# A change to a kernel

A Trainium2 kernel in raw Bass. Each change is traced through the code before it is run; then its result is given, and at the end why.

## The inputs

From the reference program:

~~~python
D_MODEL = 1024
BATCH = 1
SEQ = 2048
DEPTH = 1
DEC_BATCH = 8
DEC_SEQ = 16
PAST_LEN = 1024
CHUNK = 64
Q_BLOCK = 128
HD = 64
FOX_HEADS = 8
FOX_WIDTH = FOX_HEADS * HD
DIFF_HEADS = 4
DIFF_WIDTH = DIFF_HEADS * 2 * HD
N_BUCKETS = 32
MAX_DISTANCE = 128
NORM_EPS = 1e-6
SCALE = HD ** -0.5
NEG_INF = -1e30
_SIZES = (FOX_WIDTH, FOX_WIDTH, FOX_WIDTH, FOX_WIDTH, FOX_HEADS,
          DIFF_WIDTH, DIFF_WIDTH, DIFF_WIDTH, DIFF_WIDTH, D_MODEL, D_MODEL)
IN_WIDTH = sum(_SIZES)
SPLIT_POINTS = tuple(sum(_SIZES[:i + 1]) for i in range(len(_SIZES) - 1))
kernel_name = "fox_diffattn_gated_hybrid_stream_step"
_drawn_inputs = setup_inputs
def setup_inputs(seed: int = 0) -> dict:
    key = jax.random.key(seed)
    ks = jax.random.split(key, 24)
    nrm = lambda k, shape, s=1.0: jax.random.normal(k, shape, jnp.float32) * s
    return {
        "x_prompt": nrm(ks[0], (BATCH, SEQ, D_MODEL)),
        "x_sample": nrm(ks[1], (DEC_BATCH, DEC_SEQ, D_MODEL)),
        "cache_fox_k": nrm(ks[2], (DEPTH, DEC_BATCH, PAST_LEN, FOX_HEADS, HD)),
        "cache_fox_v": nrm(ks[3], (DEPTH, DEC_BATCH, PAST_LEN, FOX_HEADS, HD)),
        "cache_fox_logf": jax.nn.log_sigmoid(3.0 + nrm(ks[4], (DEPTH, DEC_BATCH, PAST_LEN, FOX_HEADS))),
        "cache_diff_k": nrm(ks[5], (DEPTH, DEC_BATCH, PAST_LEN, DIFF_HEADS, 2, HD)),
        "cache_diff_v": nrm(ks[6], (DEPTH, DEC_BATCH, PAST_LEN, DIFF_HEADS, 2 * HD)),
        "norm_in_g": 1.0 + nrm(ks[7], (DEPTH, D_MODEL), 0.05),
        "w_in": nrm(ks[8], (DEPTH, D_MODEL, IN_WIDTH), D_MODEL ** -0.5),
        "b_forget": 3.0 + nrm(ks[9], (DEPTH, FOX_HEADS), 0.5),
        "lambda_q1": nrm(ks[10], (DEPTH, HD), 0.1),
        "lambda_k1": nrm(ks[11], (DEPTH, HD), 0.1),
        "lambda_q2": nrm(ks[12], (DEPTH, HD), 0.1),
        "lambda_k2": nrm(ks[13], (DEPTH, HD), 0.1),
        "subln_g": 1.0 + nrm(ks[14], (DEPTH, 2 * HD), 0.05),
        "w_up_fox": nrm(ks[15], (DEPTH, FOX_WIDTH, D_MODEL), FOX_WIDTH ** -0.5),
        "w_up_diff": nrm(ks[16], (DEPTH, DIFF_WIDTH, D_MODEL), DIFF_WIDTH ** -0.5),
        "w_o": nrm(ks[17], (DEPTH, D_MODEL, D_MODEL), D_MODEL ** -0.5),
        "rel_bias": nrm(ks[18], (N_BUCKETS, DIFF_HEADS), 0.5),
        "final_norm_g": 1.0 + nrm(ks[19], (D_MODEL,), 0.05),
    }
def setup_inputs(seed=0):
    import zlib
    import numpy as np
    out = dict(_drawn_inputs(seed))
    spreads = {}
    factors = {'cache_fox_logf': 4.818, 'lambda_q1': 8.0, 'lambda_q2': 3.144, 'subln_g': 4.587}
    for name, (base, spread) in spreads.items():
        noise = np.random.default_rng([zlib.crc32(name.encode()), seed]).standard_normal(out[name].shape)
        drawn = base * np.exp(spread * noise) if base else spread * noise
        out[name] = __import__('jax').numpy.asarray(drawn.astype(out[name].dtype))
    for name, factor in factors.items():
        out[name] = (out[name] * factor).astype(out[name].dtype)
    return out
~~~

## The kernel

This version passes the check below. Parts that the changes do not touch are left out, as marked.

~~~python
import collections
import itertools
import math
from contextlib import ExitStack
import numpy as np
import concourse.bass as bass
from concourse import mybir
F32 = mybir.dt.float32
F32R = mybir.dt.float32r
BF16 = mybir.dt.bfloat16
ALU = mybir.AluOpType
ACT = mybir.ActivationFunctionType
# ... lines 13 to 20 left out
P = 128
# ... lines 22 to 26 left out
def wait(eng, sem, value, passed):
    eng.wait_ge(sem, value)
    if not isinstance(value, int):
        eng.sem_inc(passed, 1)
class Scope:
    def __init__(self, nc, ctx, prefix, keep):
        self.nc, self.ctx, self.prefix, self.keep = nc, ctx, prefix, keep
    def sb(self, name, shape, dt=F32):
        return self.ctx.enter_context(self.nc.sbuf_tensor(self.prefix + name, shape, dt))
    def ps(self, name, shape, dt=F32):
        return self.ctx.enter_context(self.nc.psum_tensor(self.prefix + name, shape, dt))
    def sem(self, name):
        sem = self.nc.alloc_semaphore(name=self.prefix + name)
        self.keep.append(sem)
        return sem
# ... lines 42 to 53 left out
def project(nc, d, keep, link):
    s = Scope(nc, None, "p_", keep)
    KT, KEYS, SEQS = KEY_TILES_S, PAST + DEC_SEQ, 4
    with ExitStack() as first:
# ... lines 58 to 63 left out
        add = r_.sb("add", [P, KEYS])
# ... lines 65 to 97 left out
        ev = s.sb("ev", [P, 2, PASS_COLS[1]])
# ... lines 99 to 134 left out
    stored = [s.sem(f"stored{i}") for i in range(2)]
# ... lines 136 to 145 left out
    v_inverted, v_summed, rows_made, merged, o_made, o_stored = (s.sem(n) for n in (
        "v_inverted", "v_summed", "rows_made", "merged", "o_made", "o_stored"))
# ... lines 148 to 243 left out
        elif ev_[0] in ("H", "T", "K", "E") or ev_[:1] + ev_[2:] == ("F", 4):
# ... lines 245 to 284 left out
    def sync(sp):
        for ev_ in EVENTS:
# ... lines 287 to 307 left out
            elif what == "S":
# ... lines 309 to 311 left out
                if kind in "zg":
                    sp.wait_ge(taken["act"], taken_at[last_chunk(g)])
                    dst = d[kind + "T"]
                    sp.dma_start(dst[ft, :, prompt_cols(p)], ev[:, g % 2, 0:n_p]).then_inc(stored[g % 2], 16)
                    if p == 0:
                        sp.dma_start(dst[ft, :, SEQ:TOKENS], ev[:, g % 2, n_p:n_p + P]).then_inc(stored[g % 2], 16)
                elif kind in "qk":
                    sp.wait_ge(taken[evictor(g)], taken_at[last_chunk(g)])
                    if p == 0:
                        sp.dma_start(d[kind + "T"][ft, :, SEQ:TOKENS], ev[:, g % 2, n_p:n_p + P]).then_inc(stored[g % 2], 16)
# ... lines 322 to 390 left out
            elif what == "U":
                n = ev_[1]
                ft, g, diff = unit(n)
                if n == 0:
# ... lines 395 to 400 left out
                    for i in range(2):
                        sp.wait_ge(stored[i], max(stored_at[g0] for g0 in stored_at if g0 < NT and g0 % 2 == i))
# ... lines 403 to 420 left out
                for b in range(SEQS):
                    for m in range(2):
                        r = b * 32 + m * DEC_SEQ
                        if diff:
                            sp.dma_start(add[r:r + DEC_SEQ, 0:P + DEC_SEQ], d["bandS"][ft - 4]).then_inc(small_in, 16)
                        else:
                            row = (g * SEQS + b) * FOX_HEADS + ft * 2 + m
                            sp.dma_start(add[r:r + DEC_SEQ, :], d["nckS"][row:row + 1, :].to_broadcast([DEC_SEQ, KEYS])).then_inc(small_in, 16)
# ... lines 429 to 440 left out
            elif what == "G":
                n = ev_[1]
                ft, g, _ = unit(n)
                sp.wait_ge(o_made, n + 1)
# ... lines 445 to 447 left out
        for n in range(2):
            sp.wait_ge(stored[n], n_stored[n])
# ... lines 450 to 460 left out
    def quiet(eng):
        eng.wait_ge(o_stored, 16 * UNITS)
        eng.wait_ge(nck_stored, 32)
    def evict(eng, g, c):
        kind = kind_of(g)
        if c == 0 and kind != "f" and g >= 2:
            before = kind_of(g - 2)
            if before != "f" and stored_at[g - 2]:
                eng.wait_ge(stored[g % 2], stored_at[g - 2])
            if before in "qk":
                eng.wait_ge(split_lo_made, split_at[g - 2])
            if before in "kv":
                eng.wait_ge(turned, turn_at["T", g - 2, len(groups(g - 2)) - 1] + 1)
        eng.wait_ge(summed, acc_at[g, c] + 1)
# ... lines 475 to 482 left out
        elif kind == "f":
            last = nc.vector.tensor_scalar(fl[pass_of(g)][:, at:at + n], src[0:FOX_HEADS], bias, None, ALU.add)
# ... lines 485 to 487 left out
    def gpsimd(pool):
        for ev_ in EVENTS:
            if ev_[0] == "R":
# ... lines 491 to 497 left out
                nc.gpsimd.tensor_scalar(ev_hi[:, 0:n_p], src, 1.0, 1.0, ALU.mult, ALU.mult).then_inc(split_hi_made, 1)
# ... lines 499 to 506 left out
    def scalar(act):
        nc.scalar.preload_act_table_set("sqrt_and_friends")
        act.wait_ge(eps_set, 2)
        for ev_ in EVENTS:
            what = ev_[0]
            if what == "W":
# ... lines 513 to 516 left out
                nc.scalar.copy(w_hi[g % 2][:], raw[:, g % 2]).then_inc(hi_made, 1)
            elif what == "N":
# ... lines 519 to 522 left out
                nc.scalar.activation(xn[:, t % 2, :], x[:, t % 3, :], ACT.Square, scale=D_MODEL ** -0.5,
# ... lines 524 to 526 left out
            elif what == "H":
# ... lines 528 to 536 left out
                nc.scalar.copy(h_hi[p][:, 4 * half:4 * half + 4, cols],
# ... lines 538 to 540 left out
            elif what == "F":
                p, step = ev_[1:]
                if step == 0:
# ... lines 544 to 546 left out
                    nc.scalar.activation(ex[p][:], ax[p][:], ACT.Exp, scale=-1.0).then_inc(f_act, 1)
                elif step == 2:
                    act.wait_ge(f_dve, p * 5 + 3)
                    nc.scalar.activation(ax[p][:], u[p][:], ACT.Ln).then_inc(f_act, 1)
# ... lines 551 to 555 left out
            elif what == "U" and ev_[1] == 0:
                act.wait_ge(set_made, 6)
                nc.scalar.activation(coef[:, 2:3], coef[:, 0:1], ACT.Exp).then_inc(set_made, 1)
                nc.scalar.activation(coef[:, 3:4], coef[:, 1:2], ACT.Exp).then_inc(set_made, 1)
            elif what == "Q":
# ... lines 561 to 565 left out
                nc.scalar.activation(e_s[:], tab[:, 0:KEYS], ACT.Exp, bias=s_stat[:, 0:1], accum_out=s_stat[:, 1:2]).then_inc(weighed, 1)
            elif what == "C1":
                act.wait_ge(past_turned, 2)
                nc.scalar.copy(line[:, 0:PAST], tab[0:BH, 0:PAST]).then_inc(line_made, 1)
    def vector(dve):
# ... lines 571 to 573 left out
        for ev_ in EVENTS:
# ... lines 575 to 579 left out
            elif what == "N":
                t = ev_[1]
                dve.wait_ge(rooted, t + 1)
                nc.vector.reciprocal(rstd[:, t:t + 1], root[:, t:t + 1]).then_inc(inverted, 1)
                dve.wait_ge(inverted, t + 1)
                nc.vector.scalar_tensor_tensor(xn[:, t % 2, :], x[:, t % 3, :], rstd[:, t:t + 1], gain[:],
                                               ALU.mult, ALU.mult).then_inc(scaled, 1)
# ... lines 587 to 608 left out
            elif what == "F":
                p, step = ev_[1:]
                k = p * 5
                if step == 1:
                    dve.wait_ge(f_act, p * 3 + 2)
                    nc.vector.tensor_scalar(u[p][:], ex[p][:], 1.0, None, ALU.add).then_inc(f_dve, 1)
                    dve.wait_ge(f_dve, k + 1)
                    nc.vector.tensor_scalar(dd[p][:], u[p][:], -1.0, None, ALU.add).then_inc(f_dve, 1)
                    dve.wait_ge(f_dve, k + 2)
                    nc.vector.tensor_tensor(dd[p][:], ex[p][:], dd[p][:], ALU.subtract).then_inc(f_dve, 1)
                elif step == 3:
                    dve.wait_ge(f_act, p * 3 + 3)
                    nc.vector.tensor_tensor(dd[p][:], dd[p][:], ax[p][:], ALU.add).then_inc(f_dve, 1)
# ... lines 622 to 639 left out
            elif what == "C1":
# ... lines 641 to 644 left out
                nc.vector.tensor_tensor_scan(cumS[:], one[0:BH].to_broadcast([BH, PAST + DEC_SEQ]), line[:], 0.0,
                                             ALU.mult, ALU.subtract).then_inc(line_made, 2)
# ... lines 647 to 668 left out
            elif what == "U" and ev_[1] == 0:
# ... lines 670 to 676 left out
                for i in range(2):
                    nc.vector.tensor_tensor_reduce(out=lam_prod[:, i, :], in0=lam_in[:, 2 * i, :], in1=lam_in[:, 2 * i + 1, :],
                                                   scale=1.0, scalar=0.0, op0=ALU.mult, op1=ALU.add,
# ... lines 680 to 683 left out
                nc.vector.tensor_scalar(coef[:, 5:6], coef[:, 4:5], -LAMBDA_INIT - 1.0, None, ALU.add).then_inc(set_made, 1)
                dve.wait_ge(set_made, 10)
                nc.vector.tensor_scalar(coef[:, 6:7], sel[:, 3 * HD:3 * HD + 1], coef[:, 5:6], 1.0, ALU.mult, ALU.add).then_inc(set_made, 1)
# ... lines 687 to 692 left out
            elif what == "Q":
# ... lines 694 to 696 left out
                if not diff:
                    tail = add[:, PAST:KEYS]
                    nc.vector.tensor_tensor(tail, tail, causal, ALU.add).then_inc(added, 1)
# ... lines 700 to 702 left out
                term = add[:, 0:P + DEC_SEQ] if diff else add[:]
                nc.vector.tensor_tensor(cut, cut, term, ALU.add).then_inc(added, 1)
# ... lines 705 to 714 left out
            elif what == "PV":
# ... lines 716 to 718 left out
                nc.vector.reciprocal(s_stat[:, 2:3], s_stat[:, 1:2]).then_inc(v_inverted, 1)
# ... lines 720 to 723 left out
                nc.vector.tensor_scalar(o_rows[:], tab[:, OP:OP + P], s_stat[:, 2:3], coef[:, 6:7] if diff else coef[:, 7:8],
                                        ALU.mult, ALU.mult).then_inc(rows_made, 1)
            elif what == "G":
# ... lines 727 to 730 left out
                nc.vector.tensor_copy(o_s[:], tab[:, OP + P:OP + P + HD]).then_inc(o_made, 1)
            elif what == "C3":
                dve.wait_ge(lfT_in, 16)
                nc.vector.tensor_tensor_scan(cum[:], one[0:FOX_HEADS].to_broadcast([FOX_HEADS, SEQ]), lfT[:], 0.0,
                                             ALU.mult, ALU.subtract).then_inc(cum_step, 1)
# ... lines 736 to 739 left out
    def tensor(pe):
# ... lines 741 to 746 left out
        for ev_ in EVENTS:
# ... lines 748 to 789 left out
            elif what == "ATT":
                if ev_[1] == ("I", 3):
                    pe.wait_ge(o_made, UNITS)
# ... lines 793 to 815 left out
            elif what == "E":
# ... lines 817 to 820 left out
                if h < 2:
                    for t in range(4):
                        kt = h * 4 + t
                        last = nc.tensor.transpose(out[:, t * P:(t + 1) * P], e_s[:, kt * P:(kt + 1) * P], ident[:])
# ... lines 825 to 827 left out
            elif what == "PV":
# ... lines 829 to 831 left out
                if n:
                    pe.wait_ge(rows_made, n)
                    pe.wait_ge(o_made, n)
                for kt in range(KT + 1):
                    for b in range(SEQS):
                        v = v_raw[:, b, kt, :] if kt < KT else v_new[:, b, :]
                        last = nc.tensor.matmul(tab[b * 32:b * 32 + 32, OP:OP + P], eT[:, kt, b * 32:b * 32 + 32], v,
                                                start=(kt == 0), stop=(kt == KT))
# ... lines 840 to 871 left out
def merge(nc, d, keep, link):
# ... lines 873 to 883 left out
    with ExitStack() as space:
# ... lines 885 to 903 left out
        O0 = [s.ps(f"O{j}", [P, 512]) for j in range(2)]
# ... lines 905 to 956 left out
    def events():
# ... lines 958 to 964 left out
        for c in range(CH):
# ... lines 966 to 994 left out
            for n, (tt, h) in enumerate(slots):
                out.append(("O", c, tt, h))
# ... lines 997 to 1081 left out
    def gpsimd(pool, events):
        for ev_ in events:
# ... lines 1084 to 1087 left out
            elif ev_[0] == "W":
                n = ev_[1]
                if n < NH:
                    pool.wait_ge(raw_in[n % STAGED], 16)
                    nc.gpsimd.tensor_scalar(up_part(up_hi, n), staged(n), 1.0, 1.0, ALU.mult, ALU.mult).then_inc(up_hi_pool, 1)
# ... lines 1093 to 1113 left out
    def scalar(act, events):
        for ev_ in events:
            what = ev_[0]
            if what == "W" and ev_[1] >= NH:
# ... lines 1118 to 1121 left out
                nc.scalar.copy(up_part(up_hi, n), staged(n)).then_inc(up_hi_made, 1)
            elif what == "WO":
# ... lines 1124 to 1126 left out
                nc.scalar.copy(wo_hi[:, k, h * 512:h * 512 + 512], wo_slot(n)).then_inc(wo_hi_made, 1)
# ... lines 1128 to 1136 left out
            elif what == "MN":
# ... lines 1138 to 1141 left out
                nc.scalar.activation(bank, bank, ACT.Ln, bias=eps).then_inc(logged, 1)
                act.wait_ge(logged, g + 1)
                nc.scalar.activation(bank, bank, ACT.Exp, scale=-0.5).then_inc(rooted, 1)
            elif what == "Y":
# ... lines 1146 to 1149 left out
                nc.scalar.copy(y_hi[:, ft_of(j), 0:width(c)], t[:, j % 2, 0:width(c)]).then_inc(y_hi_made, 1)
            elif what == "M":
# ... lines 1152 to 1155 left out
                nc.scalar.copy(m_hi[:, dt, 0:width(c)], t[:, dt % 2, 0:width(c)]).then_inc(m_hi_made, 1)
            elif what == "RA":
# ... lines 1158 to 1162 left out
                nc.scalar.activation(banks_of[tt][h][:], x[:, r % 2, h * 512:h * 512 + 512], ACT.Square, scale=D_MODEL ** -0.5,
                                     accum_out=row_col(r, h)).then_inc(squared, 1)
            elif what == "RB":
                r = row_at[ev_[1:]]
                act.wait_ge(row_step, 4 * r + 1)
                nc.scalar.activation(row_col(r, 3), row_col(r, 2), ACT.Ln).then_inc(row_act, 1)
# ... lines 1169 to 1171 left out
                nc.scalar.activation(row_col(r, 4), row_col(r, 3), ACT.Exp, scale=-0.5).then_inc(row_act, 1)
    def vector(dve, events):
        for ev_ in events:
            what = ev_[0]
            if what == "SQ" and ev_[1:] == (0, 0):
                dve.wait_ge(const_in, 16)
                nc.vector.tensor_scalar(gcol, gcol, 1.0 - LAMBDA_INIT, None, ALU.mult).then_inc(gcol_set, 1)
# ... lines 1179 to 1186 left out
            elif what == "Y":
# ... lines 1188 to 1195 left out
                if kind == "d":
                    g = c * N_DIFF + k
                    dve.wait_ge(rooted, g + 1)
                    nc.vector.scalar_tensor_tensor(y, od[:, k, 0:width(c)], gcol, mean[k % 2][:, 0:width(c)],
                                                   ALU.mult, ALU.mult).then_inc(normed, 1)
# ... lines 1201 to 1203 left out
                nc.vector.tensor_tensor(y, o, z, ALU.mult).then_inc(y_made, 1)
# ... lines 1205 to 1209 left out
            elif what == "M":
# ... lines 1211 to 1219 left out
                nc.vector.tensor_tensor(gb, gb, U[dt % 2][1][:, 0:width(c)], ALU.mult)
                nc.vector.tensor_tensor(a, ga, U[dt % 2][0][:, 0:width(c)], ALU.mult).then_inc(gated, 1)
                dve.wait_ge(gated, n)
                nc.vector.tensor_tensor(a, a, gb, ALU.add).then_inc(mixed, 1)
# ... lines 1224 to 1230 left out
            elif what == "RA":
# ... lines 1232 to 1236 left out
                nc.vector.tensor_tensor(x[:, r % 2, cut], x[:, r % 2, cut], banks_of[tt][h][:], ALU.add).then_inc(res_made, 1)
            elif what == "RB":
                r = row_at[ev_[1:]]
                dve.wait_ge(squared, 2 * r + 2)
                nc.vector.tensor_scalar(row_col(r, 2), row_col(r, 0), row_col(r, 1), EPS, ALU.add, ALU.add).then_inc(row_step, 1)
            elif what == "RC":
# ... lines 1243 to 1246 left out
                nc.vector.tensor_scalar(nt, row_col(r, 2), inv, inv, ALU.mult, ALU.mult).then_inc(row_step, 1)
                dve.wait_ge(row_step, 4 * r + 2)
                nc.vector.tensor_scalar(nt, nt, -0.5, 1.5, ALU.mult, ALU.add).then_inc(row_step, 1)
                dve.wait_ge(row_step, 4 * r + 3)
                nc.vector.tensor_scalar(inv, inv, nt, None, ALU.mult).then_inc(row_step, 1)
                dve.wait_ge(row_step, 4 * r + 4)
                nc.vector.scalar_tensor_tensor(x[:, r % 2, :], x[:, r % 2, :], inv, gain[:], ALU.mult,
                                               ALU.mult).then_inc(out_made, 1)
    def tensor(pe, events):
        for ev_ in events:
# ... lines 1257 to 1289 left out
            elif what == "O":
# ... lines 1291 to 1312 left out
def relative_buckets():
# ... lines 1314 to 1321 left out
    table[bucket, np.arange(REL)] += 1
    table[nb - 1] -= 1
    return np.stack([table, table[:, ::-1]], axis=1).copy()
QUERIES = 4 * P
BLOCKS = SEQ // QUERIES
CHUNK_KEYS = 1024
def prompt_attention(nc, d, keep, link):
    s = Scope(nc, None, "a_", keep)
    MAPS = 2
    FT = 8
    pair_of = lambda f: f // 2 + 4 * (f % 2)
    ROW_C = HD + 2
    E_SLOTS, W_SLOTS = 6, 3
    with ExitStack() as space:
        s.ctx = space
        maps = [[[s.sb(f"{n}_0{m}", [P, SEQ], F32R) for m in range(MAPS)] for n in ("q1", "k1", "q2", "k2")]]
    yield
    with ExitStack() as space:
        s.ctx = space
        with ExitStack() as small:
            s.ctx = small
            with ExitStack() as early:
                lam_prod = Scope(nc, early, "a_", keep).sb("lam_prod", [P, 2, HD])
            nmax, total = s.sb("nmax", [P, 2, 2, 8]), s.sb("total", [P, 2, 2, 8])
            nm, gap, log_sum, const = (s.sb(n, [P, 2, 8]) for n in ("nm", "gap", "log_sum", "const"))
            scaled_sum = s.sb("scaled_sum", [P, 2, 8])
            c_hi, c_lo = s.sb("c_hi", [8, P], F32R), s.sb("c_lo", [8, P], F32R)
            ident, ident16 = s.sb("ident", [P, P]), s.sb("ident16", [P, P], BF16)
            lam_in, lam = s.sb("lam_in", [P, 4, HD]), s.sb("lam", [P, 8])
            causal = s.sb("causal", [P, 1, P], BF16)
            v = [s.sb("v0", [P, PROMPT_TILES, P])]
# ... lines 1353 to 1358 stand in the diff
        q1, k1, q2, k2 = ([maps[f][n] for f in range(2)] for n in range(4))
        e = s.sb("e", [P, E_SLOTS, MAPS, QUERIES])
        w = s.sb("w", [P, W_SLOTS, QUERIES])
        o = s.sb("o", [P, 2, QUERIES])
        v.append(s.sb("v1", [P, PROMPT_TILES, P]))
        band = s.sb("band", [P, 2, 3, BAND], BF16)
        sa = [s.ps(f"sa{i}", [P, CHUNK_KEYS]) for i in range(2)]
        cT = s.ps("cT", [P, 512])
        op = s.ps("op", [P, QUERIES])
        sb_ = [s.ps(f"sb{m}", [P, QUERIES]) for m in range(MAPS)]
    yield
    maps_in = [[s.sem(f"maps_in{f}{m}") for m in range(MAPS)] for f in range(2)]
    side_in, v_in = ([s.sem(f"{n}{f}") for f in range(2)] for n in ("side_in", "v_in"))
    const_in, const_set = s.sem("const_in"), s.sem("const_set")
    ones_set, causal_set = [s.sem(f"ones_set{f}") for f in range(2)], s.sem("causal_set")
    a_scored, a_maxed, a_summed = s.sem("a_scored"), s.sem("a_maxed"), s.sem("a_summed")
    f_dve, f_act, c_turned = s.sem("f_dve"), s.sem("f_act"), s.sem("c_turned")
# ... lines 1376 to 1382 stand in the diff
    A_UNITS = []
    B_UNITS = []
    for b in range(NB):
        Q = b % BLOCKS
        for t in range(4):
            for m in range(MAPS):
                for c in range(1 + Q // 2):
                    A_UNITS.append((b, m, t, c))
        B_UNITS += [(b, kt) for kt in range(4 * Q + 4)]
    NA, NU = len(A_UNITS), len(B_UNITS)
    NUF = NU // FT
    is_diff = lambda b: b // BLOCKS % 2 == 1
    n_sums = list(itertools.accumulate([0] + [is_diff(a[0]) for a in A_UNITS]))
    n_added = list(itertools.accumulate([0] + [not is_diff(b) and kt > 0 for b, kt in B_UNITS]))
    n_total = list(itertools.accumulate([0] + [not is_diff(b) for b in range(NB)]))
    on_edge = lambda b, kt: not is_diff(b) and kt >= 4 * (b % BLOCKS)
    n_edge = list(itertools.accumulate([0] + [on_edge(b, kt) for b, kt in B_UNITS]))
    n_diff = list(itertools.accumulate([0] + [is_diff(b) for b, kt in B_UNITS]))
    a_width = lambda a: min(CHUNK_KEYS, (4 * (a[0] % BLOCKS) + a[2] + 1) * P - CHUNK_KEYS * a[3])
    a_first = {b: min(i for i, a in enumerate(A_UNITS) if a[0] == b) for b in range(NB)}
    a_last = {b: max(i for i, a in enumerate(A_UNITS) if a[0] == b) for b in range(NB)}
    b_first = {b: min(i for i, u in enumerate(B_UNITS) if u[0] == b) for b in range(NB)}
    b_last = {b: max(i for i, u in enumerate(B_UNITS) if u[0] == b) for b in range(NB)}
    two = lambda b: b % BLOCKS >= 2
    dve_at, act_at = {}, {}
    for b in range(NB):
        for step in ((["min", "gap", "scale", "add"] if is_diff(b) else ["min"]) if two(b) else []) + ["const", "hi", "lo"]:
            dve_at[b, step] = len(dve_at) + 1
        for step in ((["exp"] if two(b) else []) + ["ln"] if is_diff(b) else []):
            act_at[b, step] = len(act_at) + 1
    def side_total(f):
# ... lines 1414 to 1419 left out
    def events():
# ... lines 1421 to 1463 left out
        def target(u):
            need = max([a_work[a_last[x] + 1] - RATE * max(0, b_first[x] - LEAD - u) for x in range(2, NB)
                        if b_first[x] - LEAD >= u] + [0])
            return next(n for n in range(NA + 1) if a_work[n] >= need)
        def multiply(u):
            b = B_UNITS[u][0]
            if u == b_last[b] and not is_diff(b):
                out.append(("SUM", b))
            out.append(("V", u))
            if u == b_last[b]:
                out.append(("O", b))
        out.append(("I", 1))
        for u in range(NU):
            b, kt = B_UNITS[u]
# ... lines 1478 to 1489 left out
            if u >= 2 and is_diff(B_UNITS[u - 2][0]):
# ... lines 1491 to 1496 left out
            if b // BLOCKS == FT - 1:
                out += [("MERGE", ev) for ev in link["merge"]["early"].get(u - b_first[NB - BLOCKS], [])]
# ... lines 1499 to 1504 left out
    bank_before = {}
    latest = {}
    for ev_ in [e_ for slot in HEAD for e_ in slot] + EVENTS:
        if ev_[0] == "SUM":
            bank_before[ev_] = latest["turn"]
            latest["sum"] = ev_[1]
        elif ev_[0] == "F" and ev_[2] == 3:
            if "sum" in latest:
                bank_before[ev_] = latest["sum"]
            latest["turn"] = ev_[1]
    def valid(u):
        b, kt = B_UNITS[u]
        return slice(max(0, kt - 4 * (b % BLOCKS)) * P, QUERIES)
# ... lines 1518 to 1526 left out
    def sync(sp, events):
# ... lines 1528 to 1544 left out
        def load_v(f):
            z = f % 2
            vsrc, col = d["diff_v_p"] if f % 2 else d["fox_v_p"], f // 2
            if f >= 2:
                sp.wait_ge(multiplied, (f - 1) * NUF)
            sp.dma_start(v[z][:], vsrc.rearrange("(t p) n -> p t n", p=P)
                         [:, :, col * P:(col + 1) * P]).then_inc(v_in[z], 16)
        def load(f):
            load_side(f)
            for m in range(MAPS):
                for n in range(6):
                    load_map(f, m, n)
            load_v(f)
        for ev in events:
            if ev == ("I", 0):
                sp.dma_start(ident[:], d["ident"]).then_inc(const_in, 16)
                for n, name in enumerate(("lambda_q1", "lambda_k1", "lambda_q2", "lambda_k2")):
                    sp.dma_start(lam_in[:, n, :], d[name].to_broadcast([P, HD])).then_inc(const_in, 16)
            elif ev[0] == "MERGE":
                link["merge"]["sync"](sp, [ev[1]])
            elif ev[0] == "LS":
                load_side(ev[1])
            elif ev[0] == "LM":
                load_map(*ev[1:])
            elif ev[0] == "LV":
                load_v(ev[1])
            elif ev == ("I", 1):
                load(1)
            elif ev[0] == "L" and ev[2] == 0:
                f = ev[1]
                sp.wait_ge(b_scored, (f - 1) * 2 * NUF)
                load(f)
# ... lines 1577 to 1583 stand in the diff
            if ev == ("I", 0):
                for m in range(MAPS):
                    nc.gpsimd.memset(k2[0][m][HD:HD + 4, :].bitcast(F32), 1.0).then_inc(ones_set[0], 1)
                    nc.gpsimd.memset(q2[0][m][HD:HD + 4, :].bitcast(F32), 1.0).then_inc(ones_set[0], 1)
                pool.wait_ge(ones_set[0], 4)
                nc.gpsimd.memset(ones[:], 1.0).then_inc(ones_made, 1)
                nc.gpsimd.memset(causal[:], 0.0).then_inc(causal_set, 1)
                pool.wait_ge(causal_set, 1)
                nc.gpsimd.affine_select(out=causal[:, 0], in_=causal[:, 0], compare_op=ALU.is_ge, fill=NEG, base=0,
                                        pattern=[[-1, P]], channel_multiplier=1).then_inc(causal_set, 1)
            elif ev == ("I", 1):
                for m in range(MAPS):
                    nc.gpsimd.memset(k2[1][m][HD:HD + 4, :].bitcast(F32), 1.0).then_inc(ones_set[1], 1)
                    nc.gpsimd.memset(q2[1][m][HD:HD + 4, :].bitcast(F32), 1.0).then_inc(ones_set[1], 1)
                pool.wait_ge(ones_set[1], 4)
                for m in range(MAPS):
# ... lines 1600 to 1605 stand in the diff
                if n_edge[u]:
                    pool.wait_ge(e_masked, n_edge[u])
                else:
                    pool.wait_ge(ones_set[1], 6)
                at = valid(u).start
                square = e[:, u % E_SLOTS, :, at:at + P]
                nc.gpsimd.affine_select(out=square, in_=square, compare_op=ALU.is_ge, fill=0.0, base=0,
                                        pattern=[[0, MAPS], [1, P]], channel_multiplier=-1).then_inc(e_masked, 1)
            elif ev[0] == "F" and ev[2] == 4:
                b = ev[1]
                f, Q = b // BLOCKS, b % BLOCKS
                pool.wait_ge(f_dve, dve_at[b, "lo"])
                for m in range(MAPS):
                    for r, part in enumerate((c_hi, c_lo)):
                        pool.dma_start(q2[f % 2][m][ROW_C + r:ROW_C + r + 1, Q * QUERIES:(Q + 1) * QUERIES].bitcast(F32),
                                     part[4 * m:4 * m + 4, :].bitcast(F32)).then_inc(c_in[b % 2], 16)
    def scalar(act, events):
        for ev in events:
            if ev == ("I", 1):
                nc.scalar.preload_act_table_set("natural_log_exp_and_others")
            elif ev[0] == "MERGE":
                link["merge"]["scalar"](act, [ev[1]])
            elif ev == ("I", 2):
                act.wait_ge(const_in, 16 * 5)
                nc.scalar.copy(ident16[:], ident[:]).then_inc(const_set, 1)
# ... lines 1631 to 1636 stand in the diff
                if b >= 2 and ev[1] == a_first[b]:
                    act.wait_ge(f_dve, dve_at[b - 2, "const"])
                col = 4 * m + t
                nc.scalar.activation(scores_of(ev[1]), scores_of(ev[1]), ACT.Exp, bias=nmax[:, b % 2, c, col:col + 1],
                                     accum_out=total[:, b % 2, c, col:col + 1]).then_inc(a_summed, 1)
            elif ev[0] == "F" and is_diff(ev[1]):
                b = ev[1]
                if ev[2] == 0 and two(b):
                    act.wait_ge(f_dve, dve_at[b, "gap"])
                    nc.scalar.activation(gap[:], gap[:], ACT.Exp).then_inc(f_act, 1)
                elif ev[2] == 1:
                    if two(b):
                        act.wait_ge(f_dve, dve_at[b, "add"])
                        src = scaled_sum[:, 0, :]
                    else:
                        act.wait_ge(a_summed, n_sums[a_last[b] + 1])
                        src = total[:, b % 2, 0, :]
                    if b:
                        act.wait_ge(f_dve, dve_at[b - 1, "const"])
                    nc.scalar.activation(log_sum[:, 0, :], src, ACT.Ln).then_inc(f_act, 1)
            elif ev[0] == "E":
                u = ev[1]
                cols = valid(u)
                for m in range(MAPS):
                    act.wait_ge(b_scored, 2 * u + m + 1)
                    if m == 0 and u >= E_SLOTS:
                        if is_diff(B_UNITS[u - E_SLOTS][0]):
                            act.wait_ge(w_made, n_diff[u - E_SLOTS + 1])
                        else:
                            act.wait_ge(multiplied, u - E_SLOTS + 1)
                            act.wait_ge(e_added, n_added[u - E_SLOTS + (2 if B_UNITS[u - E_SLOTS][1] == 0 else 1)])
                    nc.scalar.activation(e[:, u % E_SLOTS, m, cols], sb_[m][:, cols], ACT.Exp).then_inc(e_made, 1)
    def vector(dve, events):
        for ev in events:
            if ev == ("I", 2):
                dve.wait_ge(const_in, 16 * 5)
                for n in range(2):
                    nc.vector.tensor_tensor_reduce(out=lam_prod[:, n, :], in0=lam_in[:, 2 * n, :], in1=lam_in[:, 2 * n + 1, :],
                                                   scale=1.0, scalar=0.0, op0=ALU.mult, op1=ALU.add,
# ... lines 1676 to 1679 left out
                nc.vector.tensor_scalar(lam[:, 5:6], lam[:, 4:5], -LAMBDA_INIT, None, ALU.add).then_inc(const_set, 1)
# ... lines 1681 to 1690 left out
            elif ev[0] == "F":
                b, z = ev[1], ev[1] % 2
                if ev[2] == 0 and two(b):
# ... lines 1694 to 1696 left out
                    if is_diff(b):
                        nc.vector.tensor_tensor(gap[:, 0, :], nm[:, 0, :], nmax[:, z, 0, :], ALU.subtract)
                        nc.vector.tensor_tensor(gap[:, 1, :], nm[:, 0, :], nmax[:, z, 1, :], ALU.subtract).then_inc(f_dve, 1)
                elif ev[2] == 1 and two(b) and is_diff(b):
                    dve.wait_ge(f_act, act_at[b, "exp"])
                    dve.wait_ge(a_summed, n_sums[a_last[b] + 1])
                    nc.vector.tensor_tensor(gap[:], gap[:], total[:, z], ALU.mult).then_inc(f_dve, 1)
                    dve.wait_ge(f_dve, dve_at[b, "scale"])
                    nc.vector.tensor_tensor(scaled_sum[:, 0, :], gap[:, 0, :], gap[:, 1, :], ALU.add).then_inc(f_dve, 1)
                elif ev[2] == 2 and not is_diff(b):
# ... lines 1707 to 1718 left out
                elif ev[2] == 4:
# ... lines 1720 to 1722 left out
                    nc.vector.tensor_copy(c_hi[:], cT[0:8, 0:P]).then_inc(f_dve, 1)
                    dve.wait_ge(f_dve, dve_at[b, "hi"])
                    nc.vector.tensor_tensor(c_lo[:], cT[0:8, 0:P], c_hi[:].bitcast(F32), ALU.subtract).then_inc(f_dve, 1)
            elif ev[0] == "W" and is_diff(B_UNITS[ev[1]][0]):
                u = ev[1]
                cols = valid(u)
                dve.wait_ge(e_made, 2 * u + 2)
                dve.wait_ge(multiplied, u - W_SLOTS + 1)
                nc.vector.scalar_tensor_tensor(w[:, u % W_SLOTS, cols], e[:, u % E_SLOTS, 1, cols], lam[:, 5:6],
                                               e[:, u % E_SLOTS, 0, cols], ALU.mult, ALU.add).then_inc(w_made, 1)
            elif ev[0] == "R" and not is_diff(B_UNITS[ev[1]][0]) and B_UNITS[ev[1]][1] > 0:
                u = ev[1]
                b, kt = B_UNITS[u]
                cols, n = valid(u), n_total[b] % 2
                now, sum_ = e[:, u % E_SLOTS, :, cols], run[:, n, :, cols]
                dve.wait_ge(e_made, 2 * u + 2)
                if on_edge(b, kt):
                    dve.wait_ge(e_masked, n_edge[u + 1])
                if kt == 1:
                    if n_total[b] >= 2:
                        dve.wait_ge(totalled, n_total[b] - 1)
                    before = e[:, (u - 1) % E_SLOTS]
                    if cols.start:
                        nc.vector.tensor_copy(run[:, n, :, 0:cols.start], before[:, :, 0:cols.start])
                    nc.vector.tensor_tensor(sum_, before[:, :, cols], now, ALU.add).then_inc(e_added, 1)
                else:
                    dve.wait_ge(e_added, n_added[u])
                    nc.vector.tensor_tensor(sum_, sum_, now, ALU.add).then_inc(e_added, 1)
            elif ev[0] == "O":
                b = ev[1]
                if is_diff(b):
                    dve.wait_ge(multiplied, b_last[b] + 1)
# ... lines 1755 to 1770 stand in the diff
            f, tile = b // BLOCKS, 4 * (b % BLOCKS) + t
            z = f % 2
            if (b % BLOCKS, t, c) == (0, 0, 0):
                pe.wait_ge(maps_in[z][m], 96 * (f // 2 + 1))
                if m == 0:
                    pe.wait_ge(side_in[z], side_total(f))
                if f == 1:
                    pe.wait_ge(ones_set[1], 6)
            if a >= 2 and is_diff(A_UNITS[a - 2][0]):
                pe.wait_ge(a_summed, n_sums[a - 1])
            elif a >= 2:
                pe.wait_ge(a_maxed, a - 1)
            qs = slice(tile * P, (tile + 1) * P)
            for half, (b0, n_b) in enumerate(banks(a_width(A_UNITS[a]))):
                wide = max(n_b, 2 * P)
                out = sa[a % 2][:, half * 512:half * 512 + wide]
                k0 = c * CHUNK_KEYS + b0
                adds = []
                for kt in range(tile + 1):
                    at = kt * P - k0
                    if is_diff(b) and tile - 1 <= kt <= tile and 0 <= at < n_b:
                        if kt == tile and kt * P > k0:
                            continue
                        n_m = 2 * P if kt < tile and at + 2 * P <= n_b else P
                        c0 = (kt - tile + 1) * P
                        adds += [(slice(at, at + n_m), band[:, 0, n, c0:c0 + n_m]) for n in range(3)]
                    elif not is_diff(b) and kt == tile and 0 <= at < n_b:
                        adds.append((slice(at, at + P), causal[:, 0]))
                high = (q2[z][m][0:ROW_C, qs], k2[z][m][0:ROW_C, k0:k0 + wide])
                if is_diff(b):
# ... lines 1801 to 1809 left out
        def scores_b(u):
            b, kt = B_UNITS[u]
            f, Q = b // BLOCKS, b % BLOCKS
            z = f % 2
            if u == b_first[b]:
                pe.wait_ge(c_in[b % 2], (b // 2 + 1) * 64)
            r = max(0, kt - 4 * Q)
            c0 = min(r, 2) * P
            ks = slice(kt * P, (kt + 1) * P)
            for m in range(MAPS):
                if u:
                    pe.wait_ge(e_made, 2 * u + m - 1)
                out = sb_[m][:, c0:QUERIES]
                qs = slice(Q * QUERIES + c0, (Q + 1) * QUERIES)
                nc.tensor.matmul(out, k1[z][m][:, ks], q1[z][m][:, qs], start=True, stop=False)
                if is_diff(b) and kt >= 4 * Q - 1:
                    t0 = kt - 4 * Q
                    lo, hi = max(t0, 0) * P, min(t0 + 2, 4) * P
                    for n in range(3):
                        nc.tensor.matmul(sb_[m][:, lo:hi], ident16[:], band[:, 1, n, lo - t0 * P:hi - t0 * P],
                                         start=False, stop=False)
                nc.tensor.matmul(out, k2[z][m][0:ROW_C + 2, ks], q2[z][m][0:ROW_C + 2, qs], start=False,
                                 stop=True).then_inc(b_scored, 1)
        def product(u):
            b, kt = B_UNITS[u]
            z, Q = b // BLOCKS % 2, b % BLOCKS
            if is_diff(b):
                pe.wait_ge(w_made, n_diff[u + 1])
            else:
                pe.wait_ge(e_made, 2 * u + 2)
                if on_edge(b, kt):
# ... lines 1841 to 1848 stand in the diff
                last = nc.tensor.matmul(op[:, cols], v[z][:, kt, :], w[:, u % W_SLOTS, cols], start=(kt == 0), stop=final)
            else:
                for m in range(MAPS):
                    last = nc.tensor.matmul(op[m * HD:(m + 1) * HD, cols], v[z][:, kt, m * HD:(m + 1) * HD],
                                            e[:, u % E_SLOTS, m, cols], start=(kt == 0), stop=final)
            last.then_inc(multiplied, 1)
        for ev in events:
            if ev == ("I", 3):
                pe.wait_ge(ones_set[0], 4)
                pe.wait_ge(const_in, 16 * 5)
                pe.wait_ge(const_set, 7)
                pe.wait_ge(causal_set, 2)
            elif ev[0] == "MERGE":
                link["merge"]["tensor"](pe, [ev[1]])
            elif ev[0] == "A":
                scores_a(ev[1])
            elif ev[0] == "B":
                scores_b(ev[1])
            elif ev[0] == "V":
                product(ev[1])
            elif ev[0] == "SUM":
                b = ev[1]
                n = n_total[b] % 2
                pe.wait_ge(ones_made, 1)
                pe.wait_ge(f_dve, dve_at[bank_before[ev], "lo"])
                pe.wait_ge(e_added, n_added[b_last[b] + 1])
                for m in range(MAPS):
                    last = nc.tensor.matmul(cT[m * HD:(m + 1) * HD, :], ones[:], run[:, n, m, :], start=True, stop=True)
                last.then_inc(totalled, 1)
            elif ev[0] == "F" and ev[2] == 3:
# ... lines 1879 to 1885 stand in the diff
            sp.wait_ge(stored[n], 16 * (NB // 2))
    def pair_done(sp):
        sp.wait_ge(b_scored, (FT - 1) * 2 * NUF)
        sp.wait_ge(multiplied, (FT - 1) * NUF)
    def first_stored(sp):
        sp.wait_ge(stored[0], 16 * ((NB - BLOCKS) // 2 + 1))
    def scores_free(pe):
# ... lines 1893 to 1899 stand in the diff
    link["attention"] = dict(pair_done=pair_done, first_stored=first_stored, scores_free=scores_free, done=done,
                             head=HEAD, sync=sync, gpsimd=gpsimd, scalar=scalar, vector=vector, tensor=tensor)
    yield dict(rest=EVENTS, finish=finish)
def sample_rows():
    out = np.zeros((P, 3 * HD + 1 + DEC_SEQ), np.float32)
    for r in range(P):
        b, m, t = r // 32, r // DEC_SEQ % 2, r % DEC_SEQ
        out[r, m * HD + b * DEC_SEQ + t] = 1
        out[r, 2 * HD + b * DEC_SEQ + t] = 1
        out[r, 3 * HD] = m
        out[r, 3 * HD + 2 + t:] = NEG
    return out
SCRATCH = dict(q_hi=(8, P, SEQ), q_lo=(8, P, SEQ), k_hi=(8, P, SEQ), k_lo=(8, P, SEQ),
               qT=(8, P, TOKENS), kT=(8, P, TOKENS), zT=(8, P, TOKENS), gT=(16, P, TOKENS), oT=(8, P, TOKENS),
               logfT=(FOX_HEADS, TOKENS), nck=(FOX_HEADS, 2, SEQ),
               nckS=(DEC_BATCH * FOX_HEADS, PAST + DEC_SEQ), wide=(2, DIFF_HEADS, P, REL),
               bandS=(DIFF_HEADS, DEC_SEQ, P + DEC_SEQ))
INPUTS = ["x_prompt", "x_sample", "cache_fox_k", "cache_fox_v", "cache_fox_logf", "cache_diff_k", "cache_diff_v",
          "norm_in_g", "w_in", "b_forget", "lambda_q1", "lambda_k1", "lambda_q2", "lambda_k2", "subln_g",
          "w_up_fox", "w_up_diff", "w_o", "rel_bias", "final_norm_g"]
OUTPUTS = [("y_prompt", (SEQ, D_MODEL), (1, SEQ, D_MODEL)), ("y_sample", (P, D_MODEL), (DEC_BATCH, DEC_SEQ, D_MODEL))]
for _part, _rows, _lead in (("p", SEQ, (1, 1, SEQ)), ("s", P, (1, DEC_BATCH, DEC_SEQ))):
    OUTPUTS += [(f"fox_k_{_part}", (_rows, WIDTH), (*_lead, FOX_HEADS, HD)),
                (f"fox_v_{_part}", (_rows, WIDTH), (*_lead, FOX_HEADS, HD)),
                (f"fox_logf_{_part}", (_rows, FOX_HEADS), (*_lead, FOX_HEADS)),
                (f"diff_k_{_part}", (_rows, WIDTH), (*_lead, DIFF_HEADS, 2, HD)),
                (f"diff_v_{_part}", (_rows, WIDTH), (*_lead, DIFF_HEADS, 2 * HD))]
def attend(nc, d, keep):
    link = {}
    with ExitStack() as ctx:
        first, second, third = project(nc, d, keep, link), prompt_attention(nc, d, keep, link), merge(nc, d, keep, link)
# ... lines 1931 to 1936 left out
        after = next(second)
        before = next(first)
# ... lines 1939 to 1989 left out
~~~

## The check

Each version is built for the chip and then run in the instruction-level simulator with its race detector on. The run must end, and the outputs must be finite and agree with the reference within bounds. A version can fail by a data race, a semaphore race, a deadlock, NaN or inf, wrong values, a read of memory that it has not written, or a refusal by the build. The simulator fills memory that was never written with NaN and refuses most reads of bytes that still belong to an earlier tile.

## Change 1, to the kernel above

~~~diff
--- before.py
+++ after.py
@@ -1353,6 +1353,7 @@
             link["v0"] = v[0]
             run = s.sb("run", [P, 2, MAPS, QUERIES])
             ones = s.sb("ones", [P, HD])
+            o_raw = s.sb("o_raw", [P, QUERIES])
         s.ctx = space
         s.sb("space", [P, 6 * D_MODEL])
         maps.append([[s.sb(f"{n}_1{m}", [P, SEQ], F32R) for m in range(MAPS)] for n in ("q1", "k1", "q2", "k2")])
@@ -1376,7 +1377,7 @@
     c_in = [s.sem(f"c_in{i}") for i in range(2)]
     b_scored, e_made, w_made, multiplied = (s.sem(n) for n in ("b_scored", "e_made", "w_made", "multiplied"))
     e_masked, e_added, ones_made = s.sem("e_masked"), s.sem("e_added"), s.sem("ones_made")
-    totalled, o_inverted = s.sem("totalled"), s.sem("o_inverted")
+    totalled, o_divided, total_out, op_taken = (s.sem(n) for n in ("totalled", "o_divided", "total_out", "op_taken"))
     o_made = s.sem("o_made")
     stored = [s.sem(f"stored{i}") for i in range(2)]
     NB = FT * BLOCKS
@@ -1577,7 +1578,10 @@
             elif ev[0] == "O":
                 b = ev[1]
                 f, Q = b // BLOCKS, b % BLOCKS
-                sp.wait_ge(o_made, b + 1)
+                if is_diff(b):
+                    sp.wait_ge(o_made, b + 1 - n_total[b + 1])
+                else:
+                    sp.wait_ge(o_divided, n_total[b + 1])
                 sp.dma_start(d["oT"][pair_of(f), :, Q * QUERIES:(Q + 1) * QUERIES], o[:, b % 2, :]).then_inc(stored[b % 2], 16)
     def gpsimd(pool, events):
         for ev in events:
@@ -1600,6 +1604,12 @@
                     nc.gpsimd.memset(k2[1][m][HD:HD + 2, :].bitcast(F32), 0.0).then_inc(ones_set[1], 1)
             elif ev[0] == "MERGE":
                 link["merge"]["gpsimd"](pool, [ev[1]])
+            elif ev[0] == "O" and not is_diff(ev[1]):
+                b = ev[1]
+                pool.wait_ge(op_taken, n_total[b + 1])
+                pool.wait_ge(e_masked, n_edge[b_last[b] + 1])
+                nc.gpsimd.tensor_tensor(o[:, b % 2, :], o_raw[:], o[:, b % 2, :], ALU.divide).then_inc(o_divided, 1)
+                pool.wait_ge(o_divided, n_total[b + 1])
             elif ev[0] == "E" and on_edge(*B_UNITS[ev[1]]):
                 u = ev[1]
                 pool.wait_ge(e_made, 2 * u + 2)
@@ -1631,6 +1641,18 @@
                 act.wait_ge(const_set, 3)
                 nc.scalar.activation(lam[:, 2:3], lam[:, 0:1], ACT.Exp).then_inc(const_set, 1)
                 nc.scalar.activation(lam[:, 3:4], lam[:, 1:2], ACT.Exp).then_inc(const_set, 1)
+            elif ev[0] == "SUM":
+                b = ev[1]
+                act.wait_ge(totalled, n_total[b + 1])
+                if b >= 2:
+                    act.wait_ge(stored[b % 2], b // 2 * 16)
+                nc.scalar.copy(o[:, b % 2, :], cT[:]).then_inc(total_out, 1)
+            elif ev[0] == "O" and not is_diff(ev[1]):
+                b = ev[1]
+                act.wait_ge(multiplied, b_last[b] + 1)
+                if n_total[b]:
+                    act.wait_ge(o_divided, n_total[b])
+                nc.scalar.copy(o_raw[:], op[:]).then_inc(op_taken, 1)
             elif ev[0] == "X" and is_diff(A_UNITS[ev[1]][0]):
                 b, m, t, c = A_UNITS[ev[1]]
                 act.wait_ge(a_maxed, ev[1] + 1)
@@ -1755,16 +1777,6 @@
                     if b >= 2:
                         dve.wait_ge(stored[b % 2], b // 2 * 16)
                     nc.vector.tensor_copy(o[:, b % 2, :], op[:]).then_inc(o_made, 1)
-                else:
-                    dve.wait_ge(o_inverted, n_total[b + 1])
-                    dve.wait_ge(multiplied, b_last[b] + 1)
-                    nc.vector.tensor_tensor(o[:, b % 2, :], op[:], o[:, b % 2, :], ALU.mult).then_inc(o_made, 1)
-            elif ev[0] == "SUM":
-                b = ev[1]
-                dve.wait_ge(totalled, n_total[b + 1])
-                if b >= 2:
-                    dve.wait_ge(stored[b % 2], b // 2 * 16)
-                nc.vector.reciprocal(o[:, b % 2, :], cT[:]).then_inc(o_inverted, 1)
     def tensor(pe, events):
         def scores_a(a):
             b, m, t, c = A_UNITS[a]
@@ -1841,8 +1853,10 @@
                     pe.wait_ge(e_masked, n_edge[u + 1])
             if kt == 0 and b % BLOCKS == 0:
                 pe.wait_ge(v_in[z], 16 * (b // BLOCKS // 2 + 1))
-            if kt == 0 and b:
-                pe.wait_ge(o_made, b)
+            if kt == 0 and b and is_diff(b - 1):
+                pe.wait_ge(o_made, b - n_total[b])
+            elif kt == 0 and b:
+                pe.wait_ge(op_taken, n_total[b])
             final = kt - 4 * Q == 3
             cols = valid(u)
             if is_diff(b):
@@ -1879,7 +1893,7 @@
                 b = ev[1]
                 pe.wait_ge(f_dve, dve_at[b, "const"])
                 if ev in bank_before:
-                    pe.wait_ge(o_inverted, n_total[bank_before[ev] + 1])
+                    pe.wait_ge(total_out, n_total[bank_before[ev] + 1])
                 nc.tensor.transpose(cT[0:8, 0:P], const[:, 0, :], ident[:]).then_inc(c_turned, 1)
     def finish(sp):
         for n in range(2):
@@ -1893,7 +1907,8 @@
         pe.wait_ge(a_summed, n_sums[NA])
     def done(eng):
         eng.wait_ge(multiplied, NU)
-        eng.wait_ge(o_made, NB)
+        eng.wait_ge(o_made, NB - n_total[NB])
+        eng.wait_ge(o_divided, n_total[NB])
         eng.wait_ge(f_dve, dve_at[NB - 1, "lo"])
         for n in range(2):
             eng.wait_ge(stored[n], 16 * (NB // 2))
~~~

### Trace

1. The hunks in order.
   - H1: adds `o_raw` [P, 512] fp32, 2048 bytes per partition, in the `small` scope after `ones`.
   - H2: drops semaphore `o_inverted`; adds `o_divided`, `total_out`, `op_taken`.
   - H3: the SP store waits on `o_made` for diff blocks and on `o_divided` for others.
   - H4: GpSimd gets a divide `o_raw / o` into `o[:, b % 2]`.
   - H5: ScalarE copies `cT` to `o` at SUM and `op` to `o_raw` at O.
   - H6: VectorE loses the reciprocal and the multiply.
   - H7: PE's wait before reusing bank `op` is split by block kind.
   - H8: the transpose into `cT` waits on `total_out`.
   - H9: `done` waits on both final counts.

2. Space for H1. `small` closes at `s.ctx = space`, and `s.sb("space", [P, 6 * D_MODEL])` then takes 24576 bytes before `maps.append`. Can the longer `small` run past that pad into the second map set? In bytes: `nmax` 128, `total` 128, four small tiles 256, `scaled_sum` 64, `c_hi` and `c_lo` 1024, `ident` 512, `ident16` 256, `lam_in` 1024, `lam` 32, `causal` 256, `v0` 8192, `run` 8192, `ones` 256. That makes 20320. With `o_raw` it is 22368, leaving 2208 under the pad. `lam_prod` (512) has already been released, so later tiles reuse its bytes. The maps are not touched, and the pad keeps all later addresses unchanged. Which project or merge buffers share these bytes at other times is in left-out lines.

3. Counts. `FT = 8`, `BLOCKS = 4`, `NB = 32`. Blocks 0-3 are not diff, 4-7 are diff, and so on. `n_total[4] = 4`, `n_total[8] = 4`, `n_total[32] = 16`.
   - b = 0: SP waits `o_divided` ≥ 1.
   - b = 4: SP waits `o_made` ≥ 5 - 4 = 1, the first diff copy.
   - b = 8: `o_divided` ≥ 5, the fifth divide.
   - b = 31: `o_made` ≥ 32 - 16 = 16.
   
   `done` wants 16 and 16. All agree.

4. Bank `op`. For b = 1, PE waits `op_taken` ≥ 1, raised by the ScalarE copy that reads `op` for b = 0. For b = 4, the previous block is not diff, so it waits `op_taken` ≥ 4. For b = 5, `is_diff(4)` gives `o_made` ≥ 5 - 4 = 1. For b = 8, `o_made` ≥ 4. For b = 28 it is `op_taken` ≥ 16. The reader waits `multiplied` ≥ `b_last[b] + 1`. Neither side can meet the other in the bank.

5. Bank `cT`. PE's SUM waits `f_dve` for the last turn's "lo", which is VectorE's last read of `cT`. The ScalarE copy waits `totalled`, and the next turn waits `total_out` ≥ `n_total[bank_before[ev] + 1]`. `SUM` sets `latest["sum"]`, so this is the right count. Could two SUMs follow with no turn between? PE's first product of block b+1 waits `op_taken` for b, whose ScalarE copy follows the `cT` copy in strict FIFO, so the later SUM is still behind that read.

6. Does the divide see the total? GpSimd waits `op_taken`, not `total_out`. Both come from ScalarE, with SUM emitted by `multiply` before the V and the O of the same block. The Trainium skill calls the ScalarE queue strict FIFO and says engine-attached updates fire at completion. Issue order by itself is not completion, but the second copy's update fires at its completion, and the first copy is ahead of it in that queue. The kernel's checked code uses the same inference: the two `gap` subtractions carry one increment on the second, and ScalarE then reads both halves. So one later increment covers the earlier write, under the same detector.

7. Buffer `o`. For b ≥ 2, ScalarE waits `stored[b % 2]` ≥ `b // 2 * 16`: 16 for b = 2, 64 for b = 8 (stores of 0, 2, 4, 6). Block 6's VectorE write is behind its own store. VectorE's diff write keeps `stored`. GpSimd writes in place elementwise, and SP stores after `o_divided`. Nothing overlaps.

8. Buffer `o_raw`. Its first reader at b = 0 waits `op_taken` ≥ 1, so it was written whole. At b = 1 ScalarE waits `o_divided` ≥ 1 before rewriting; at b = 8, ≥ 4. The write-after-read is held.

9. GpSimd neighbours. Before dividing, it waits its own `e_masked` ≥ `n_edge[b_last[b] + 1]`. For b = 0 that is 4, raised by the four edge E events. Those precede `("V", b_last)` and hence O. It then waits `o_divided` for its own result. Both divide operands are fp32 in SBUF, so the ban on GpSimd reaching PSUM is respected. Is `ALU.divide` accepted in a GpSimd `tensor_tensor`? The Trainium skill does not say; this stays a residual risk.

10. Removed VectorE waits: `totalled`, `multiplied`, `stored` and `o_inverted`. Did a later VectorE write lean on them? Rewriting `run` at kt = 1 has `totalled` ≥ `n_total[b] - 1`: at b = 2 it waits 1, the PE read of slot 0. W has `multiplied` ≥ `u - W_SLOTS + 1`. The diff O branch has its own `multiplied` and `stored`. ScalarE's reuse of an `e` slot waits `multiplied` and `e_added`. Each keeps a direct wait.

11. Deadlock. ScalarE now blocks at SUM and O. At SUM it needs PE's same event, which needs `e_added` through `b_last`. VectorE formerly blocked at that same SUM, so its R events had to be listed before it; ScalarE's E events feeding them come earlier still. At O it needs V of `b_last`, listed just before, and `o_divided` of the previous plain block, whose O is far earlier. `stored` for b-2 needs SP at O(b-2), also earlier. PE's product of b+1 needs ScalarE's O(b), listed earlier. No edge points forward in the printed parts; the exact spacing is in left-out lines.

12. Values. `cT` rows `m * HD` to `(m + 1) * HD` hold the same column sum through `ones`, matching the `op` rows of map m. The kt = 0 unit covers all 512 columns, so every total is a positive sum of exponentials. Dividing equals the old multiply by reciprocal up to rounding. ScalarE copies fp32 PSUM to fp32 SBUF, and copy is filler in every table set.

13. Each new semaphore has one incrementing engine: `total_out` and `op_taken` on ScalarE, `o_divided` on GpSimd. The final `o_divided` of 16 covers the last of both ScalarE counts before teardown.

14. Weighing: no printed line gives a race, a cycle or a bad count. The riskiest new access is the GpSimd read of the total in `o`, closed by `pool.wait_ge(op_taken, n_total[b + 1])` behind the FIFO copies. What remains is whether divide is accepted on that engine, plus hidden users of the 2 KiB. The forecast is a pass.

Verdict before the run: it passes the check (chance of passing: 82 in 100).

### Result

The version was refused by the build.

~~~text
AssertionError: tensor_tensor on nc.gpsimd: divide with in0 dt.float32, in1 dt.float32 and out dt.float32 has no Pool-engine datapath: with a floating-point out the Pool engine runs only pow, or add, subtract and mult on floating-point inputs (neuron-cc: NCC_IBIR766 "the Pool engine only supports pow/add/subtract/mult for float TensorTensor", or NCC_IXCG966 / NCC_IXCG083 when in0 is a 32- or 64-bit integer); use nc.vector.tensor_tensor
  line 1984, in hybrid_step: attend(nc, d, keep)
  line 1961, in attend: @block.gpsimd
  line 1964, in _: link["attention"]["gpsimd"](pool, after["rest"])
  line 1611, in gpsimd: nc.gpsimd.tensor_tensor(o[:, b % 2, :], o_raw[:], o[:, b % 2, :], ALU.divide).then_inc(o_divided, 1)
~~~

## Trying a fix

The build refuses line 1611, where `nc.gpsimd.tensor_tensor` carries `ALU.divide` with in0, in1 and out all dt.float32. For a floating-point out the Pool engine's `tensor_tensor` runs only pow, or add, subtract and mult on floating-point inputs. Hunk H4 set this off; step 9 left its acceptance open. The message's advice, `nc.vector.tensor_tensor`, would return the final pass to VectorE.

A repair has to hand GpSimd a reciprocal, so that mult suffices. ScalarE already holds the total at SUM, and `Ln` followed by `Exp` with scale -1.0 gives 1/total there. VectorE's old reciprocal would also do, but this keeps SUM on ScalarE as intended. The in-place Exp needs Ln's completion, so `total_out` rises by two per block. No other printed GpSimd line divides.

~~~diff
--- before.py
+++ after.py
@@ -1607,7 +1607,8 @@
             elif ev[0] == "O" and not is_diff(ev[1]):
                 b = ev[1]
+                pool.wait_ge(total_out, 2 * n_total[b + 1])
                 pool.wait_ge(op_taken, n_total[b + 1])
                 pool.wait_ge(e_masked, n_edge[b_last[b] + 1])
-                nc.gpsimd.tensor_tensor(o[:, b % 2, :], o_raw[:], o[:, b % 2, :], ALU.divide).then_inc(o_divided, 1)
+                nc.gpsimd.tensor_tensor(o[:, b % 2, :], o_raw[:], o[:, b % 2, :], ALU.mult).then_inc(o_divided, 1)
                 pool.wait_ge(o_divided, n_total[b + 1])
             elif ev[0] == "E" and on_edge(*B_UNITS[ev[1]]):
@@ -1647,5 +1648,7 @@
                 if b >= 2:
                     act.wait_ge(stored[b % 2], b // 2 * 16)
-                nc.scalar.copy(o[:, b % 2, :], cT[:]).then_inc(total_out, 1)
+                nc.scalar.activation(o[:, b % 2, :], cT[:], ACT.Ln).then_inc(total_out, 1)
+                act.wait_ge(total_out, 2 * n_total[b + 1] - 1)
+                nc.scalar.activation(o[:, b % 2, :], o[:, b % 2, :], ACT.Exp, scale=-1.0).then_inc(total_out, 1)
             elif ev[0] == "O" and not is_diff(ev[1]):
                 b = ev[1]
@@ -1894,5 +1897,5 @@
                 pe.wait_ge(f_dve, dve_at[b, "const"])
                 if ev in bank_before:
-                    pe.wait_ge(total_out, n_total[bank_before[ev] + 1])
+                    pe.wait_ge(total_out, 2 * n_total[bank_before[ev] + 1] - 1)
                 nc.tensor.transpose(cT[0:8, 0:P], const[:, 0, :], ident[:]).then_inc(c_turned, 1)
     def finish(sp):
~~~

Mult on fp32 SBUF operands is in the message's allowed list. Ln raises `total_out` to 2n-1, which frees `cT` for PE, and Exp raises it to 2n, which GpSimd awaits. Exp is ordered after Ln, so PE's uncounted increment is safe. Both functions sit in the preloaded set, and totals are positive. Small Ln/Exp rounding, and a fault in the moved waits that the refusal hid, remain as risks; a pass is likely. Chance of passing: 80 in 100.

The patched version passed the check.

The run confirms that the build accepts the multiply on GpSimd and that the check passes; the patched version was not run on a chip. The patch cures the fault. A reciprocal handed to GpSimd is one repair and not, as the try's "has to" puts it, the only one, since VectorE's old reciprocal and multiply passed the check before the change. The patch gives up a direct quotient for `Exp` of minus `Ln`, which rounds differently, and adds a second ScalarE pass in place at each SUM. The new `total_out` wait on GpSimd was not tested alone, so its need is not proven.

## Why change 1 failed

The deciding rule comes from the builder, which checks the operation together with the engine and the operand types while it traces the Pool program, before any count or order can matter. Before the change, VectorE took the reciprocal of `cT` and multiplied `op` by it, so no two-tensor divide was asked of GpSimd.

On a chip. The build refuses this version, so no program exists and nothing reaches a chip.

The trace in hindsight. Step 9 is where the forecast failed. It asked "Is `ALU.divide` accepted in a GpSimd `tensor_tensor`?" and left that as a residual risk, yet step 14 forecast a pass and the verdict stayed at 82 in 100. Memory and dtype were checked while the question of the opcode stayed open. The printed code offered a hint: the GpSimd arithmetic it shows uses `ALU.mult`, and no float divide stands on that engine.

Step 6 took the later `op_taken` increment as cover for the earlier ScalarE write of `o`. The build stopped before any detector ran, so that inference was not tested. The patched version has GpSimd wait on `total_out` as well, so its pass does not rest on it.

The byte sum of step 2 recounts to 20320 and 22368, with 2208 under the pad, and the patch adds no tile. The counts of step 3 hold.

To carry over. When a change moves two-tensor float arithmetic to GpSimd, check the ALU operation against what the Pool engine runs (pow, add, subtract, mult, by the message) as well as memory and dtype; an open question about an opcode's legality should weigh heavily in the forecast.
